# A change to a kernel

A Trainium2 kernel in raw Bass. Each change is traced through the code before it is run; then its result is given, and at the end why.

## The inputs

From the reference program:

~~~python
D_MODEL = 1024
BATCH = 1
SEQ = 1024
DEPTH = 2
DEC_BATCH = 8
DEC_SEQ = 4
PAST_LEN = 8192
PAGE_SIZE = 128
HEAD_DIM = 64
A_HEADS = 8
A_KV_HEADS = 2
CMP_LEN = 32
CMP_STRIDE = 16
CMP_HID = 128
SEL_BLOCK = 64
N_SEL = 16
SWA_WIN = 512
B_HEADS = 4
DILATIONS = ((128, 1), (512, 4), (2048, 16))
C_HEADS = 16
C_KV_HEADS = 4
NUM_BUCKETS = 32
MAX_DISTANCE = 2048
Q_BLOCK = 128
RMS_EPS = 1e-6
NEG = -1e30
TINY = 1e-30
FORCE = 1e9
N_EVEN = (DEPTH + 1) // 2
N_ODD = DEPTH // 2
A_WIDTH = A_HEADS * HEAD_DIM
B_WIDTH = B_HEADS * HEAD_DIM
C_WIDTH = C_HEADS * HEAD_DIM
KV_A = A_KV_HEADS * HEAD_DIM
KV_C = C_KV_HEADS * HEAD_DIM
BIAS_HEADS = A_HEADS + len(DILATIONS) * B_HEADS
EVEN_SIZES = (A_WIDTH, 2 * KV_A, 2 * KV_A, 2 * KV_A, 3 * A_HEADS, A_WIDTH) + (3 * B_WIDTH,) * len(DILATIONS) + (B_WIDTH,)
ODD_SIZES = (C_WIDTH, KV_C, KV_C, C_HEADS, C_WIDTH)
EVEN_IN = sum(EVEN_SIZES)
ODD_IN = sum(ODD_SIZES)
F32 = jnp.float32
kernel_name = 'nsa_dilated_fox_hybrid_step'
def setup_inputs(seed: int = 0) -> dict:
    key = jax.random.key(seed)
    keys = iter(jax.random.split(key, 32))
    n_pages = PAST_LEN // PAGE_SIZE
    n_pool = (5 * DEC_BATCH * n_pages + 3) // 4
    def nrm(shape, scale=1.0):
        return scale * jax.random.normal(next(keys), shape, F32)
    page_table = jax.random.permutation(next(keys), n_pool)[:DEC_BATCH * n_pages].reshape(DEC_BATCH, n_pages).astype(jnp.int32)
    return {
        'x_prompt': nrm((BATCH, SEQ, D_MODEL)),
        'x_sample': nrm((DEC_BATCH, DEC_SEQ, D_MODEL)),
        'cache_nsa': nrm((N_EVEN, n_pool, PAGE_SIZE, 4, A_KV_HEADS, HEAD_DIM)),
        'cache_nsa_win': nrm((N_EVEN, DEC_BATCH, min(SWA_WIN, PAST_LEN), 2, A_KV_HEADS, HEAD_DIM)),
        'cache_dil_w128': nrm((N_EVEN, DEC_BATCH, min(DILATIONS[0][0], PAST_LEN), 2, B_HEADS, HEAD_DIM)),
        'cache_dil_w512': nrm((N_EVEN, DEC_BATCH, min(DILATIONS[1][0], PAST_LEN), 2, B_HEADS, HEAD_DIM)),
        'cache_dil_w2048': nrm((N_EVEN, DEC_BATCH, min(DILATIONS[2][0], PAST_LEN), 2, B_HEADS, HEAD_DIM)),
        'cache_fox': nrm((N_ODD, n_pool, PAGE_SIZE, 2, C_KV_HEADS, HEAD_DIM)),
        'cache_fox_logf': jax.nn.log_sigmoid(2.0 + nrm((N_ODD, n_pool, PAGE_SIZE, C_HEADS))),
        'page_table': page_table,
        'rel_bias': nrm((NUM_BUCKETS, BIAS_HEADS), 0.5),
        'norm_e': 1.0 + nrm((N_EVEN, D_MODEL), 0.05),
        'w_in_e': nrm((N_EVEN, D_MODEL, EVEN_IN), D_MODEL ** -0.5),
        'cmp_pe': nrm((N_EVEN, 2, CMP_LEN, HEAD_DIM), 0.1),
        'cmp_w1': nrm((N_EVEN, 2, CMP_LEN * HEAD_DIM, CMP_HID), (CMP_LEN * HEAD_DIM) ** -0.5),
        'cmp_w2': nrm((N_EVEN, 2, CMP_HID, HEAD_DIM), CMP_HID ** -0.5),
        'w_out_e': nrm((N_EVEN, A_WIDTH + B_WIDTH, D_MODEL), (A_WIDTH + B_WIDTH) ** -0.5),
        'norm_o': 1.0 + nrm((N_ODD, D_MODEL), 0.05),
        'w_in_o': nrm((N_ODD, D_MODEL, ODD_IN), D_MODEL ** -0.5),
        'b_f': 2.0 + nrm((N_ODD, C_HEADS), 0.1),
        'w_out_o': nrm((N_ODD, C_WIDTH, D_MODEL), C_WIDTH ** -0.5),
        'norm_f': 1.0 + nrm((D_MODEL,), 0.05),
    }
def setup_inputs(seed=0):
    import zlib
    import numpy as np
    out = dict(_drawn_inputs(seed))
    spreads = {}
    factors = {'cache_nsa': 3.221, 'cmp_pe': 4.245}
    for name, (base, spread) in spreads.items():
        noise = np.random.default_rng([zlib.crc32(name.encode()), seed]).standard_normal(out[name].shape)
        drawn = base * np.exp(spread * noise) if base else spread * noise
        out[name] = jnp.asarray(drawn.astype(out[name].dtype))
    for name, factor in factors.items():
        out[name] = (out[name] * factor).astype(out[name].dtype)
    return out
~~~

## The kernel

This version passes the check below. Parts that the changes do not touch are left out, as marked.

~~~python
import math
from contextlib import ExitStack, contextmanager
import numpy as np
import concourse.bass as bass
from concourse import mybir
F32 = mybir.dt.float32
ALU = mybir.AluOpType
ACT = mybir.ActivationFunctionType
AX = mybir.AxisListType
ds = bass.ds
D_MODEL = 1024
SEQ = 1024
DEC_BATCH = 8
# ... lines 14 to 21 left out
CMP_LEN, CMP_STRIDE, CMP_HID = 32, 16, 128
# ... lines 23 to 28 left out
N_ALL = SEQ + N_TOK
TILES = SEQ // 128
BIAS_HEADS = A_HEADS + 3 * B_HEADS
N_PAGES = PAST // PAGE
# ... lines 33 to 40 left out
CMP_OUT = [(8 * N_PAGES - 1), (SEQ // CMP_STRIDE - 1)]
# ... lines 42 to 123 left out
    for src, dst in ((E.cache_nsa_win, E.o_win_sample), (E.cache_dil_w128, E.o_dil0_sample), (E.cache_dil_w512, E.o_dil1_sample),
                     (E.cache_dil_w2048, E.o_dil2_sample)):
# ... lines 126 to 139 left out
def project(nc, E, name, sources, gain, weights, out, width, chunks, tail, with_chunk=None, beside=None):
    KT = D_MODEL // 128
    XS, WS = 4, 3
    cuts = [(c * width, width) for c in range(chunks)] + ([(chunks * width, tail)] if tail else [])
    NC = len(cuts)
    NT = TILES + 1
    size = lambda t: 128 if t < TILES else N_TOK
    with ExitStack() as s:
        sb = lambda n, sh, d=F32: s.enter_context(nc.sbuf_tensor(f"{name}_{n}", sh, d))
        sem = s.enter_context(signals(nc, name))
        PS = E.PS
        xT = sb("xT", [128, KT, N_ALL])
# ... lines 152 to 158 left out
        (sumsq, mean, root, normed, turned, xt_done, prod, evac, g_in, junk) = map(sem, (
            "sumsq", "mean", "root", "normed", "turned", "xt_done", "prod", "evac", "g_in", "junk"))
        x_in = [sem(f"x_in{i}") for i in range(XS)]
        w_in = [sem(f"w_in{i}") for i in range(WS)]
        stored = [sem(f"stored{t}") for t in range(NT)]
# ... lines 164 to 169 left out
        with nc.Block() as block:
# ... lines 171 to 226 left out
                def hold(signal, value_):
                    if value_ > 0:
                        dve.wait_ge(signal, value_)
                        dve.sem_inc(junk, 1)
# ... lines 231 to 267 left out
            def _(pe):
                def hold(signal, value_):
                    if value_ > 0:
                        pe.wait_ge(signal, value_)
                        pe.sem_inc(junk, 1)
                def turn(i):
                    n = size(i)
                    hold(normed, i + 1)
                    hold(xt_done, i)
                    for k in range(KT):
                        last = nc.tensor.transpose(PS[:, k * n:(k + 1) * n], xn[0:n, i % 2, k * 128:(k + 1) * 128], E.ident[0:n, 0:n])
                    last.then_inc(turned, 1)
# ... lines 280 to 301 left out
class Gates:
    NP = DEC_BATCH // 2
    STEPS = 9
    CHUNK, NT = FC // 368, TILES + 1
# ... lines 306 to 315 left out
        self.nc, self.E, self.junk = nc, E, junk
        self.table = sb("table", [128, self.NP], mybir.dt.int32)
        self.after, self.after2 = sb("after", [128, 128]), sb("after2", [128, 128])
# ... lines 319 to 325 left out
        nc, E = self.nc, self.E
# ... lines 327 to 359 left out
        nc, E = self.nc, self.E
        w, x = job // self.STEPS, job % self.STEPS
        def hold(signal, value_):
            if value_ > 0:
                pe.wait_ge(signal, value_)
                pe.sem_inc(self.junk, 1)
# ... lines 366 to 404 left out
        V, E = self.nc.vector, self.E
        w, x = job // self.STEPS, job % self.STEPS
        def hold(signal, value_):
            if value_ > 0:
                dve.wait_ge(signal, value_)
                dve.sem_inc(self.junk, 1)
# ... lines 411 to 458 left out
        V = self.nc.vector
# ... lines 460 to 463 left out
        nc, E = self.nc, self.E
# ... lines 465 to 483 left out
        self.nc, self.E, self.junk = nc, E, junk
# ... lines 485 to 490 left out
        E = self.E
        pool.dma_start(self.oh[:], E.c_oh_rows).then_inc(self.oh_in, 16)
        pool.dma_start(self.ohc[:], E.c_oh_cmp_p[:, 0:60]).then_inc(self.ohc_in, 16)
        at = 0
        for k, _, nh in self.KINDS:
# ... lines 496 to 506 left out
        nc, E = self.nc, self.E
        def hold(signal, value_):
            if value_ > 0:
                pe.wait_ge(signal, value_)
                pe.sem_inc(self.junk, 1)
# ... lines 512 to 527 left out
        V, E = self.nc.vector, self.E
# ... lines 529 to 537 left out
        elif job in (19, 23):
# ... lines 539 to 545 left out
def prompt_pairs(nc, E, name, pairs):
    NPAIR = len(pairs)
    with ExitStack() as s:
        sb = lambda n, sh: s.enter_context(nc.sbuf_tensor(f"{name}_{n}", sh, F32))
        sem = s.enter_context(signals(nc, name))
        PS = E.PS
# ... lines 552 to 558 left out
        S = sb("S", [128, 4, 2, 1024])
# ... lines 560 to 565 left out
        (score, s_free, limit, prob, turned, value, oT_ok, fin_mm, fin_ok, stored, junk, prep_mm, prep_ok, masked, rd_ok) = map(sem, (
            "score", "s_free", "limit", "prob", "turned", "value", "oT_ok", "fin_mm", "fin_ok", "stored", "junk", "prep_mm", "prep_ok",
            "masked", "rd_ok"))
        copied = [sem("copied0"), sem("copied1")]
# ... lines 570 to 576 left out
        units, unit_at = [], []
# ... lines 578 to 629 left out
        with nc.Block() as block:
# ... lines 631 to 704 left out
            def _(pe):
# ... lines 706 to 711 left out
                def hold(signal, value_):
                    if fresh(signal, value_):
                        pe.wait_ge(signal, value_)
                        pe.sem_inc(junk, 1)
# ... lines 716 to 757 left out
                def turn(i):
                    p, n = steps[i]
                    kw = KW[p]
                    at = -1
                    for g, _, places in groups(i):
                        hold(copied[g % 2], g // 2)
                        for x, (h, j) in enumerate(places):
                            if h != at:
                                wait(prob, 2 * i + h + 1)
                                at = h
                            last = nc.tensor.transpose(t_at(g, kw, 128 * x, 128 * x + 128), S[:, i % 4, h, j * kw:j * kw + kw], E.ident[:])
                        last.then_inc(turned, 1)
# ... lines 770 to 787 left out
                def finish(p, half):
                    bank6()
                    done["fin"] += 1
                    wait(oT_ok, 2 * p + half + 1)
                    for i in range(4):
                        last = nc.tensor.transpose(PS[:, PREP + 128 * i:PREP + 128 * i + 128], oT[:, half, 128 * i:128 * i + 128], E.ident[:])
                    last.then_inc(fin_mm, 1)
# ... lines 795 to 816 left out
            def _(dve):
# ... lines 818 to 824 left out
                def hold(signal, value_):
                    if fresh(signal, value_):
                        dve.wait_ge(signal, value_)
                        dve.sem_inc(junk, 1)
# ... lines 829 to 831 left out
                def limits(i):
# ... lines 833 to 873 left out
                    for x in range(parts - 1):
                        V.tensor_tensor(m, m, m2[:, x].unsqueeze(2), ALU.max)
                        dve.drain()
                    V.tensor_scalar(st[:, i % 4].unsqueeze(2), m, -1.0, -0.1 * NEG, ALU.mult, ALU.min).then_inc(limit, 1)
                def copies(i):
                    p, n = steps[i]
                    for g, x, places in groups(i):
                        if g % 2:
                            dve.wait_ge(turned, g + 1)
                            n = 128 * len(places)
                            V.tensor_copy(pT[0:KW[p], i % 2, 128 * x:128 * x + n], t_at(g, KW[p], 0, n)).then_inc(copied[1], 1)
                def finish(p, half):
                    u = p % 2
                    x = o[:, u, 4 * half:4 * half + 4]
                    hold(fin_mm, 2 * p + half + 1)
                    V.tensor_scalar(rd[:], x[:, :, :, HD + 1], TINY, None, ALU.max)
                    dve.drain()
                    V.reciprocal(rd[:], rd[:])
                    dve.drain()
                    V.tensor_tensor(x[:, :, :, 0:HD], PS[:, PREP:PREP + 512].rearrange("p (n h d) -> p n h d", n=4, h=2),
                                    rd[:].unsqueeze(3).to_broadcast([128, 4, 2, HD]), ALU.mult).then_inc(fin_ok, 1)
                for i in range(3):
                    limits(i)
                for i, (p, n) in enumerate(steps):
                    copies(i)
                    if i + 3 < len(steps):
                        limits(i + 3)
                    if n == 6:
                        finish(p, 0)
                    if p and n == 2:
                        finish(p - 1, 1)
                finish(NPAIR - 1, 1)
            @block.scalar
            def _(act):
                def prepare(p, j):
                    kind, x = preps[p][j]
                    u = p % 2
                    if kind == "f" and p >= 2:
                        act.wait_ge(s_free, unit_at[TILES * (p - 1)])
                        act.sem_inc(junk, 1)
                    act.wait_ge(prep_mm, prep_at[p] + j + 1)
                    if kind == "q":
                        nc.scalar.activation(qT[:, u, 512 * x:512 * x + 512], PS[:, PREP:PREP + 512], ACT.Copy, scale=SCALE).then_inc(prep_ok, 1)
                    elif kind == "k":
# ... lines 918 to 922 left out
                def probs(i):
                    p, n = steps[i]
                    act.wait_ge(limit, i + 1)
                    for h in range(2):
                        x = S[:, i % 4, h, 0:length[i]]
                        nc.scalar.activation(x, x, ACT.Exp, bias=st[:, i % 4, h:h + 1], accum_out=o[:, p % 2, n, h, HD + 1:HD + 2]).then_inc(prob, 1)
                def copies(i):
                    p, n = steps[i]
                    for g, x, places in groups(i):
                        if g % 2 == 0:
                            act.wait_ge(turned, g + 1)
                            n = 128 * len(places)
                            nc.scalar.activation(pT[0:KW[p], i % 2, 128 * x:128 * x + n], t_at(g, KW[p], 0, n), ACT.Copy).then_inc(copied[0], 1)
                def half_out(p, half):
                    if p:
                        act.wait_ge(fin_mm, 2 * p + half - 1)
                        act.sem_inc(junk, 1)
                    act.wait_ge(value, 2 * p + half + 1)
                    nc.scalar.activation(oT[:, half], PS[:, OUT:OUT + 512], ACT.Copy).then_inc(oT_ok, 1)
# ... lines 942 to 945 left out
                for i, (p, n) in enumerate(steps):
                    early, late = prep_slots(p + 1, n)
                    copies(i)
# ... lines 949 to 952 left out
                    if n == 4:
                        half_out(p, 0)
                    if p and n == 0:
                        half_out(p - 1, 1)
                    for j in late:
                        prepare(p + 1, j)
# ... lines 959 to 989 stand in the diff
        zero_out = sem("zero_out")
# ... lines 991 to 1001 stand in the diff
            u, q = source[n]
# ... lines 1003 to 1009 stand in the diff
            else:
                at = 32 * h + 8 * q
                _, pages = nc.values_load_multi_w_load_instructions(E.page_table[b:b + 1, at:at + 8], engines=(eng.engine,),
                                                                    min_val=0, max_val=N_POOL - 1,
                                                                    skip_runtime_bounds_check_because="the page table names pages of the pool")
                for i in range(8):
# ... lines 1016 to 1038 stand in the diff
                    for u in range(NU):
                        if n in (first_group[min(u + 3, NU)] + 3, first_group[min(u + 3, NU)] + 4):
                            store(sp, u)
                for u in range(NU - 3, NU):
# ... lines 1043 to 1056 stand in the diff
            def _(pe):
                def hold(signal, value_):
# ... lines 1059 to 1068 stand in the diff
                        hold(copied[l], k - 1)
                    for l in range(2):
                        for i in range(4):
# ... lines 1072 to 1126 stand in the diff
                def hold(signal, value_):
# ... lines 1128 to 1215 stand in the diff
    OUTS = (E.OA[0], E.OA[2], E.OB[1], E.OB[2], E.OB[0])
    BK = (None, None, 1, 2, 0)
    kind = lambda x: KINDS[x // 2]
    keys_of = lambda x: 512 if x < 4 else 128
    heads = lambda x: 8 if x < 4 else 4
    width = lambda x: 128 if x < 4 else 256
    groups_of = lambda x: 2 if kind(x) in ("b1", "b2") else 1
    first_group = [4 * sum(groups_of(y) for y in range(x)) for x in range(NX + 1)]
    n_loads = lambda x: 2 if kind(x) == "cmp" else 1
    fills = lambda x, n: sum(n_loads(y) for y in range(n % KS, x + 1, KS))
    with ExitStack() as s:
        sb = lambda n, sh: s.enter_context(nc.sbuf_tensor(f"{name}_{n}", sh, F32))
        sem = s.enter_context(signals(nc, name))
        PS = E.PS
        kv = sb("kv", [128, KS, 4, 2048])
# ... lines 1231 to 1241 left out
        (ra_in, rw_in, rb_in, ohc_in, ohw_in, ohb_in, c_in, zeroed, paired, tabs_ok, rows_mm, q_ok, tab_mm, tab_ok, sn_mm, sn_ok, junk) = map(sem, (
            "ra_in", "rw_in", "rb_in", "ohc_in", "ohw_in", "ohb_in", "c_in", "zeroed", "paired", "tabs_ok", "rows_mm", "q_ok", "tab_mm",
            "tab_ok", "sn_mm", "sn_ok", "junk"))
        (turned, scored, s_free, maxed, expd, pt_mm, pt_ok, valued, fin, imp_mm, a_ok, sum_mm, ranked, picked) = map(sem, (
            "turned", "scored", "s_free", "maxed", "expd", "pt_mm", "pt_ok", "valued", "fin", "imp_mm", "a_ok", "sum_mm", "ranked", "picked"))
        tcopied, stored = ([sem(f"{n}{i}") for i in range(2)] for n in ("tcopied", "stored"))
        kv_in = [[sem(f"kv_in{n}_{j}") for j in range(4)] for n in range(KS)]
        caches = {"b0": E.cache_dil_w128, "b1": E.cache_dil_w512, "b2": E.cache_dil_w2048}
        def load(eng, x, j):
# ... lines 1251 to 1254 left out
            if k == "cmp":
                eng.dma_start(t[:, 0:512], E.kc_s[b].rearrange("(p i) w -> p (i w)", p=128)).then_inc(signal, 16)
                eng.dma_start(t[:, 512:1024], E.vc_s[b].rearrange("(p i) w -> p (i w)", p=128)).then_inc(signal, 16)
            elif k == "win":
                eng.dma_start(t[:, 0:1024], E.cache_nsa_win[0, b].rearrange("(p i) x g d -> p (i x g d)", p=128)).then_inc(signal, 16)
            elif k == "b0":
# ... lines 1261 to 1271 left out
        with ExitStack() as s2:
# ... lines 1273 to 1276 left out
            with nc.Block() as block:
# ... lines 1278 to 1286 left out
                def _(pool):
                    nc.gpsimd.memset(qa[:], 0.0)
                    nc.gpsimd.memset(qb[:], 0.0)
                    nc.gpsimd.memset(qt[:], 0.0).then_inc(zeroed, 1)
# ... lines 1291 to 1293 left out
                    nc.gpsimd.memset(pTm[:], 0.0).then_inc(zeroed, 1)
# ... lines 1295 to 1304 left out
                    def hold(signal, value_):
                        pe.wait_ge(signal, value_)
                        pe.sem_inc(junk, 1)
# ... lines 1308 to 1348 left out
                def _(dve):
                    V = nc.vector
                    def hold(signal, value_):
                        dve.wait_ge(signal, value_)
                        dve.sem_inc(junk, 1)
# ... lines 1354 to 1366 left out
                    for g in range(2):
# ... lines 1368 to 1370 left out
                        for k in range(3):
                            for p in range(2):
                                n = 128 + 32 * (2 * k + p)
                                src, c = PS[d, n:n + 32].rearrange("d (b t) -> d b t", t=4), 8 * p + 4 * g
# ... lines 1375 to 1392 left out
        S = sb("S", [128, 2, NN + 512])
        pT = sb("pT", [128, 2, 512])
        def evict(eng, x, js, e):
            G = groups_of(x)
            for j in js:
                for p in range(G):
                    n = first_group[x] + j * G + p
                    if n % 2 == e:
# ... lines 1401 to 1405 left out
                        dst, ps = kT[:, x % 2, j, 512 * p:512 * p + w], PS[:, 512 * e:512 * e + w]
                        last = nc.vector.tensor_copy(dst, ps) if e else nc.scalar.activation(dst, ps, ACT.Copy)
                        last.then_inc(tcopied[e], 1)
        with nc.Block() as block:
# ... lines 1410 to 1440 left out
                def hold(signal, value_):
                    if fresh(signal, value_):
                        pe.wait_ge(signal, value_)
                        pe.sem_inc(junk, 1)
# ... lines 1445 to 1528 left out
            def _(dve):
                V = nc.vector
                def hold(signal, value_):
                    if value_ > 0:
                        dve.wait_ge(signal, value_)
                        dve.sem_inc(junk, 1)
                def limits(x):
# ... lines 1536 to 1538 left out
                    bias = table[:, x // 2] if x < 4 else table_b[:, BK[x // 2]]
# ... lines 1540 to 1564 left out
                def finish(x):
                    e, H, at = x % 2, width(x) // 64, 3072 + 512 * (x % 2)
                    hold(valued, x + 1)
                    dve.drain()
                    last = V.tensor_scalar(o[:, e, 0:HD], PS[:, at:at + HD], rg[:, e, 0:1], None, ALU.mult)
                    for h in range(1, H):
                        dve.drain()
                        last = V.scalar_tensor_tensor(o[:, e, 0:HD], PS[:, at + 64 * h:at + 64 * h + 64], rg[:, e, h:h + 1], o[:, e, 0:HD], ALU.mult, ALU.add)
                    last.then_inc(fin, 1)
                    if kind(x) == "cmp":
                        hold(imp_mm, x + 1)
                        V.tensor_scalar(A[:, x, :], PS[:, 2560:2689], rd[:, e:e + 1], None, ALU.mult).then_inc(a_ok, 1)
# ... lines 1577 to 1627 left out
def paged_attention(nc, E, name, src, q0, P, new_kv, pages_of, column, out, fox, PG, US):
# ... lines 1629 to 1638 left out
    with ExitStack() as s:
        sb = lambda n, sh: s.enter_context(nc.sbuf_tensor(f"{name}_{n}", sh, F32))
        sem = s.enter_context(signals(nc, name))
        PS = E.PS
        kv = sb("kv", [128, US, PG, 2 * W])
        kT = sb("kT", [128, P, 4, KW])
        S = sb("S", [128, 2, P, KW])
# ... lines 1646 to 1662 left out
        (valued, turned, scored, s_free, maxed, expd, pt_mm, pt_ok, o_ok, m1, t1, m2, t2, m3, m4, m5, combined, fin, junk, zeroed) = map(sem, (
            "valued", "turned", "scored", "s_free", "maxed", "expd", "pt_mm", "pt_ok", "o_ok", "m1", "t1", "m2", "t2", "m3", "m4", "m5",
            "combined", "fin", "junk", "zeroed"))
        tcopied, stored, dec_in = ([sem(f"{n}{i}") for i in range(2)] for n in ("tcopied", "stored", "dec_in"))
# ... lines 1667 to 1728 left out
                    def hold(signal, value_):
                        pe.wait_ge(signal, value_)
                        pe.sem_inc(junk, 1)
# ... lines 1732 to 1778 left out
                    def hold(signal, value_):
                        dve.wait_ge(signal, value_)
                        dve.sem_inc(junk, 1)
# ... lines 1782 to 1855 left out
        def t_bank(n):
            at = (0, 512, 2560)[n % 3]
            return PS[:, at:at + 512]
        def evict(eng, r, j, e):
            n = 4 * r + j
            if n % 2 == e:
                eng.wait_ge(turned, n + 1)
                dst, ps = kT[:, :, j, :], t_bank(n).rearrange("k (p n) -> k p n", p=P)
# ... lines 1864 to 1867 left out
        with nc.Block() as block:
# ... lines 1869 to 1881 left out
            def _(pe):
# ... lines 1883 to 1888 left out
                def hold(signal, value_):
                    if fresh(signal, value_):
                        pe.wait_ge(signal, value_)
                        pe.sem_inc(junk, 1)
# ... lines 1893 to 1895 left out
                def turn(r, j):
                    n = 4 * r + j
                    hold(kv_in[n % US], 16 * PG * (n // US + 1))
                    if n >= 3:
                        wait(tcopied[(n - 3) % 2], (n - 3) // 2 + 1)
                    for p in range(P):
                        for i in range(PG):
                            at = KW * p + 128 * i
                            last = nc.tensor.transpose(t_bank(n)[:, at:at + 128], kv[:, n % US, i, p * 128:p * 128 + 128], E.ident[:])
                    last.then_inc(turned, 1)
# ... lines 1906 to 1979 left out
                def hold(signal, value_):
                    if fresh(signal, value_):
                        dve.wait_ge(signal, value_)
                        dve.sem_inc(junk, 1)
# ... lines 1984 to 2110 left out
def mix(nc, E, name, even, weights, x_of, out_of, gain):
    KT = weights.shape[0] // 128
    WZ = KT * 128
    NT = TILES + 1
    IN = 4
    size = lambda i: 128 if i < TILES else N_TOK
    with ExitStack() as s:
        sb = lambda n, sh: s.enter_context(nc.sbuf_tensor(f"{name}_{n}", sh, F32))
        sem = s.enter_context(signals(nc, name))
        PS = E.PS
# ... lines 2121 to 2138 left out
        (g_in, tanh_ok, wsub, wexp, weight, part_b, mixed_ok, turned, mT_ok, prod, y_ok, sumsq, mean, root, normed, silu_ok, junk) = map(sem, (
            "g_in", "tanh_ok", "wsub", "wexp", "weight", "part_b", "mixed_ok", "turned", "mT_ok", "prod", "y_ok", "sumsq", "mean", "root",
            "normed", "silu_ok", "junk"))
        loaded = [sem(f"loaded{i}") for i in range(IN)]
        stored = [sem(f"stored{i}") for i in range(2)]
        w_in = [sem(f"w_in{k}") for k in range(KT)]
# ... lines 2145 to 2284 left out
                def hold(signal, value_):
                    dve.wait_ge(signal, value_)
                    dve.sem_inc(junk, 1)
# ... lines 2288 to 2364 left out
                def hold(signal, value_):
                    if value_ > 0:
                        pe.wait_ge(signal, value_)
                        pe.sem_inc(junk, 1)
                def turn(i):
                    n = size(i)
                    hold(mixed_ok, i + 1)
                    if even:
                        hold(part_b, 4 * (i + 1))
                    hold(mT_ok, i - 1)
                    for k in range(KT):
                        at = 1024 * (i % 2) + k * 128
                        last = nc.tensor.transpose(PS[:, at:at + n], mixed[0:n, i % 2, k * 128:k * 128 + 128], E.ident[0:n, 0:n])
                    last.then_inc(turned, 1)
# ... lines 2379 to 2397 left out
def load_constants(nc, E, s):
    sb = lambda n, sh: s.enter_context(nc.sbuf_tensor(n, sh, F32))
    E.PS = s.enter_context(nc.psum_tensor("PS", [128, 4096], F32))
    E.ident, E.flip, E.causal, E.same_half = (sb(n, [128, 128]) for n in ("ident", "flip", "causal", "same_half"))
    E.tabx = sb("tabx", [33, BIAS_HEADS])
    E.ones = sb("ones", [128, 128])
    E.halves = sb("halves", [2, 128])
    E.spread = sb("spread", [8, 128])
    E.group_of = sb("group_of", [64, 4])
    E.half_of = sb("half_of", [64, 4])
    E.c_all = sb("c_all", [128, TILES, C_HEADS])
    cin, table = s.enter_context(nc.semaphore("constants_in")), s.enter_context(nc.semaphore("table_in"))
    E.states = s.enter_context(nc.semaphore("states"))
# ... lines 2411 to 2426 left out
    E.HE, E.HO = dram("HE", (N_ALL, EVEN_IN)), dram("HO", (N_ALL, ODD_IN))
    E.rows = dram("bias_rows", (29, 1152))
    E.cmp_rows = dram("cmp_rows", (8, 128, 120))
    E.kc_p, E.vc_p = dram("kc_p", (CMP_OUT[1] + 1, 128)), dram("vc_p", (CMP_OUT[1] + 1, 128))
    E.kc_s, E.vc_s = dram("kc_s", (DEC_BATCH, CMP_OUT[0] + 1, 128)), dram("vc_s", (DEC_BATCH, CMP_OUT[0] + 1, 128))
    E.decay = dram("decay", (DEC_BATCH, C_HEADS, PAST))
    E.new_bias = dram("new_bias", (N_TOK, C_HEADS * 4))
    E.neg_c = dram("neg_c", (C_HEADS, SEQ))
    E.OA = [dram(f"OA{i}", (N_ALL, A_HEADS * OW)) for i in range(3)]
    E.OB = [dram(f"OB{i}", (N_ALL, B_HEADS * OW)) for i in range(3)]
    E.OC = dram("OC", (N_ALL, C_HEADS * OW))
    E.select = dram("select", (DEC_BATCH, 8, 2 * N_PAGES))
    E.H1 = dram("H1", (N_ALL, D_MODEL))
def pair(kind, src, q, k, v, out, o, bias, first, kv, shared, order=1):
# ... lines 2441 to 2443 left out
    for name, kind, k0, v0, out, bias, first in (("cmp", "cmp", 0, 0, E.OA[0], 0, lambda n: n),
                                                 ("win", "rows", KWIN, VWIN, E.OA[2], 0, lambda n: max(0, n - 4)),
                                                 ("sel", "rows", KSEL, VSEL, E.OA[1], 8, lambda n: 0)):
# ... lines 2447 to 2450 left out
        at = B0 + 768 * g
# ... lines 2452 to 2497 left out
    E, arrays = Env(), {}
# ... lines 2499 to 2501 left out
        E.__dict__[name] = nc.dram_tensor(f"in_{name}", a.shape, mybir.dt.from_np(a.dtype), kind="ExternalInput").ap()
# ... lines 2503 to 2511 left out
~~~

## The check

Each version is built for the chip and then run in the instruction-level simulator with its race detector on. The run must end, and the outputs must be finite and agree with the reference within bounds. A version can fail by a data race, a semaphore race, a deadlock, NaN or inf, wrong values, a read of memory that it has not written, or a refusal by the build. The simulator fills memory that was never written with NaN and refuses most reads of bytes that still belong to an earlier tile.

## Change 1, to the kernel above

~~~diff
--- before.py
+++ after.py
@@ -959,31 +959,39 @@
                 half_out(NPAIR - 1, 1)
 def compress(nc, E, name):
     SLOTS = 6
-    units = [(None, 0, 1, CMP_OUT[1])] + [(b, h, 4, 255 + h) for b in range(DEC_BATCH) for h in range(2)]
+    units = [(None, 0, 1, 32)] + [(b, h, 4, 128) for b in range(DEC_BATCH) for h in range(2)]
     NU = len(units)
+    NX = 2 * NU
+    rounds_of = lambda u: units[u][2] if u < NU else 0
     first_group = [sum(x[2] for x in units[:u]) for u in range(NU + 1)]
     source = [(u, q) for u in range(NU) for q in range(units[u][2])]
     n_dma = [4 if units[u][0] is None else 8 for u, q in source]
     landed = lambda n: 16 * sum(n_dma[x] for x in range(n + 1) if x % SLOTS == n % SLOTS)
-    chunks = lambda u: 64 * units[u][2]
-    start = lambda u: 0 if units[u][1] else 1
+    turn_no = lambda u, kv, q: 2 * first_group[u] + kv * units[u][2] + q
+    all_turns = lambda x: turn_no(x // 2, x % 2, units[x // 2][2])
+    ODD, EVEN = 0, 1
+    E_CHUNK, O_CHUNK = 0, 1
+    PE_AT = 32
     pages_of = E.cache_nsa[0].rearrange("n p x g d -> n p (x g d)")
     with ExitStack() as s:
         sb = lambda n, sh: s.enter_context(nc.sbuf_tensor(f"{name}_{n}", sh, F32))
         sem = s.enter_context(signals(nc, name))
         PS = E.PS
         pairs = sb("pairs", [128, SLOTS, 4, 2, 256])
-        xT = sb("xT", [128, 2, 2, 2, 8, 257])
-        w1 = sb("w1", [128, 2, 16, CMP_HID])
+        xT = sb("xT", [128, 2, 2, 2, 2, 8, 128])
+        xd = sb("xd", [128, 2, 2, 2, 8, 128])
+        w1 = sb("w1", [128, 2, 3, 8, CMP_HID])
         w2 = sb("w2", [CMP_HID, 2, HD])
-        pe_rows, pe_T = sb("pe_rows", [32, 128]), sb("pe_T", [128, 32])
-        pb, hb = sb("pb", [128, 2]), sb("hb", [128, 2])
-        th, xb = sb("th", [128, 2, 2, 256]), sb("xb", [128, 2, 2, 256])
-        hid = sb("hid", [128, 2, 2, 256])
+        pe_rows = sb("pe_rows", [32, 128])
+        pb = sb("pb", [128, 2])
+        both = sb("both", [128, 2, 2, 2, 129])
+        th, xb = sb("th", [128, 2, 2, 2, 128]), sb("xb", [128, 2, 2, 2, 128])
+        hid = sb("hid", [128, 2, 2, 2, 128])
         res = sb("res", [128, 2, 2, 2, 128])
         zero = sb("zero", [DEC_BATCH, 128])
-        (w_in, w2_in, pe_in, ready, setup, turned, hidden, tanh_ok, x_ok, silu, out_mm, made, junk, zeroed) = map(sem, (
-            "w_in", "w2_in", "pe_in", "ready", "setup", "turned", "hidden", "tanh_ok", "x_ok", "silu", "out_mm", "made", "junk", "zeroed"))
+        (w_in, w2_in, pe_in, ready, setup, turned, hidden, tanh_ok, x_ok, silu, out_mm, made, junk, zeroed, diff_ok, both_mm, both_ok, pb_ok) = map(sem, (
+            "w_in", "w2_in", "pe_in", "ready", "setup", "turned", "hidden", "tanh_ok", "x_ok", "silu", "out_mm", "made", "junk", "zeroed",
+            "diff_ok", "both_mm", "both_ok", "pb_ok"))
         copied = [sem(f"copied{l}") for l in range(2)]
         p_in = [sem(f"p_in{x}") for x in range(SLOTS)]
         stored = [sem(f"stored{x}") for x in range(2)]
@@ -991,11 +999,11 @@
         def t_bank(k, l):
             return 1024 * (k % 2) + 512 * l
         def copy_turned(eng, u, q, kv, l):
-            k = 2 * (first_group[u] + q) + kv
+            k = turn_no(u, kv, q)
             eng.wait_ge(turned, k + 1)
             for g in range(2):
-                dst = xT[64 * l:64 * l + 64, u % 2, kv, g, :, 1 + 64 * q:65 + 64 * q]
-                x = PS[64 * g:64 * g + 64, t_bank(k, l):t_bank(k, l) + 512].rearrange("p (n l) -> p l n", l=8)
+                dst = xT[64 * l:64 * l + 64, u % 2, kv, g, :, :, 32 * q:32 * q + 32].rearrange("p e l n -> p l e n")
+                x = PS[64 * g:64 * g + 64, t_bank(k, l):t_bank(k, l) + 512].rearrange("p (n e l) -> p l e n", e=2, l=8)
                 last = nc.vector.tensor_copy(dst, x) if l else nc.scalar.activation(dst, x, ACT.Copy)
             last.then_inc(copied[l], 1)
         def load(eng, n):
@@ -1003,7 +1011,8 @@
             b, h = units[u][0], units[u][1]
             x = n % SLOTS
             if n >= SLOTS:
-                eng.wait_ge(turned, 2 * (n - SLOTS) + 2)
+                v, r = source[n - SLOTS]
+                eng.wait_ge(turned, turn_no(v, 1, r) + 1)
             if b is None:
                 for i in range(4):
                     eng.dma_start(pairs[:, x, i], E.HE[256 * i:256 * i + 256, KCMP:KCMP + 256].rearrange("(p l) w -> p l w", l=2)).then_inc(p_in[x], 16)
@@ -1016,23 +1025,26 @@
                     eng.dma_start(pairs[64 * (i % 2):64 * (i % 2) + 64, x, i // 2],
                                   pages_of[ds(pages[i], 1), :, 0:256].rearrange("x (p l) w -> (x p) l w", l=2)).then_inc(p_in[x], 16)
         def store(eng, u):
-            b, h, _, NK = units[u]
+            b, h, _, n = units[u]
             for kv in range(2):
                 eng.wait_ge(made, 2 * u + kv + 1)
-                dst = (E.kc_p, E.vc_p)[kv] if b is None else (E.kc_s, E.vc_s)[kv][b]
-                at = 255 * h
-                for i in range(2):
-                    n = min(128, NK - 128 * i)
-                    if n > 0:
-                        eng.dma_start(dst[at + 128 * i:at + 128 * i + n], res[0:n, u % 2, kv, i]).then_inc(stored[u % 2], 16)
-        def hidden_ps(x, w):
-            v = PS[:, 2048 + 512 * (x % 2):2560 + 512 * (x % 2)].rearrange("p (g n) -> p g n", g=2)
-            return v[:, :, 0:w]
+                dst = ((E.kc_p, E.vc_p)[kv] if b is None else (E.kc_s, E.vc_s)[kv][b]).rearrange("(i two) w -> i two w", two=2)
+                at = 128 * h
+                eng.dma_start(dst[at:at + n, 0], res[0:n, u % 2, kv, EVEN]).then_inc(stored[u % 2], 16)
+                a = 0 if h else 1
+                eng.dma_start(dst[at - 1 + a:at - 1 + n, 1], res[a:n, u % 2, kv, ODD]).then_inc(stored[u % 2], 16)
+        def hidden_ps(x):
+            return PS[:, 2048 + 512 * (x % 2):2560 + 512 * (x % 2)].rearrange("p (w g n) -> p w g n", w=2, g=2)
+        def both_ps(x):
+            at = 3072 + 512 * (x % 2) + 256
+            return PS[:, at:at + 256].rearrange("p (g n) -> p g n", g=2)
         with nc.Block() as block:
             @block.sync
             def _(sp):
-                sp.dma_start(w1[:], E.cmp_w1[0].rearrange("k (c p) h -> p k c h", p=128)).then_inc(w_in, 16)
                 sp.dma_start(pe_rows[:], E.cmp_pe[0].rearrange("k (c l) d -> (k c) (l d)", l=2)).then_inc(pe_in, 16)
+                for k in range(2):
+                    for f in range(2):
+                        sp.dma_start(w1[:, k, 2 * f], E.cmp_w1[0, k, 1024 * f:1024 * f + 1024].rearrange("(c p) h -> p c h", p=128)).then_inc(w_in, 16)
                 for n in range(0, len(source), 2):
                     if n:
                         load(sp, n)
@@ -1043,14 +1055,14 @@
                     store(sp, u)
                 sp.wait_ge(zero_out, 32)
                 for x in range(2):
-                    sp.wait_ge(stored[x], sum(32 if units[u][0] is None else 64 for u in range(NU) if u % 2 == x))
+                    sp.wait_ge(stored[x], sum(64 for u in range(NU) if u % 2 == x))
             @block.gpsimd
             def _(pool):
                 nc.gpsimd.memset(zero[:], 0.0).then_inc(zeroed, 1)
                 pool.wait_ge(zeroed, 1)
                 for o in (E.kc_s, E.vc_s):
                     pool.dma_start(o[:, CMP_OUT[0]], zero[:]).then_inc(zero_out, 16)
-                pool.wait_ge(w_in, 16)
+                pool.wait_ge(w_in, 64)
                 for n in range(1, len(source), 2):
                     load(pool, n)
             @block.tensor
@@ -1059,10 +1071,9 @@
                     if value_ > 0:
                         pe.wait_ge(signal, value_)
                         pe.sem_inc(junk, 1)
-                def turn(u, j):
-                    q, kv = j // 2, j % 2
+                def turn(u, kv, q):
                     n = first_group[u] + q
-                    k = 2 * n + kv
+                    k = turn_no(u, kv, q)
                     if kv == 0:
                         hold(p_in[n % SLOTS], landed(n))
                     for l in range(2):
@@ -1072,55 +1083,51 @@
                             at = t_bank(k, l) + 128 * i
                             last = nc.tensor.transpose(PS[:, at:at + 128], pairs[:, n % SLOTS, i, l, kv * 128:kv * 128 + 128], E.ident[:])
                     last.then_inc(turned, 1)
-                def out_layer(u, kv):
-                    x = 2 * u + kv
-                    NK = units[u][3]
+                def out_layer(x):
+                    u, kv = x // 2, x % 2
+                    n = units[u][3]
                     hold(silu, x + 1)
+                    for w in range(2):
+                        for g in range(2):
+                            at = 3072 + 512 * kv + 128 * w + 64 * g
+                            last = nc.tensor.matmul(PS[0:n, at:at + 64], hid[:, kv, w, g, 0:n], w2[:, kv, :], start=True, stop=True)
+                    last.then_inc(out_mm, 1)
+                def hidden_layer(x):
+                    u, kv = x // 2, x % 2
+                    n = units[u][3]
+                    m = n if u else PE_AT + 1
+                    turns = {6 * q + 2: q for q in range(rounds_of(u + 1))}
+                    for l in range(2):
+                        hold(copied[l], all_turns(x))
                     hold(made, x - 1)
-                    for i in range(2):
-                        n = min(128, NK - 128 * i)
-                        for g in range(2):
-                            if n > 0:
-                                at = 3072 + 512 * kv + 128 * i + 64 * g
-                                last = nc.tensor.matmul(PS[0:n, at:at + 64], hid[:, kv, g, 128 * i:128 * i + n], w2[:, kv, :], start=True, stop=True)
-                    last.then_inc(out_mm, 1)
-                def hidden_layers(u):
-                    NK = units[u][3]
-                    a = start(u)
-                    after = {8 * j + 1: j for j in range(2 * units[u + 1][2])} if u + 1 < NU else {}
-                    for kv in range(2):
-                        x = 2 * u + kv
-                        for l in range(2):
-                            hold(copied[l], 2 * first_group[u + 1] - 1 + kv)
-                        hold(tanh_ok, x - 1)
-                        hold(x_ok, x - 1)
-                        for g in range(2):
-                            for c in range(16):
-                                at = a + c // 8
-                                last = nc.tensor.matmul(hidden_ps(x, NK)[:, g], w1[:, kv, c, :], xT[:, u % 2, kv, g, c % 8, at:at + NK],
-                                                        start=(c == 0), stop=(c == 15))
-                                if g == 1 and c == 15:
-                                    last.then_inc(hidden, 1)
-                                j = after.get(32 * kv + 16 * g + c)
-                                if j is not None:
-                                    turn(u + 1, j)
-                            if g == 0 and x:
-                                out_layer((x - 1) // 2, (x - 1) % 2)
+                    for c in range(24):
+                        f, l = c // 8, c % 8
+                        if c == 8:
+                            hold(diff_ok, x + 1)
+                            hold(x_ok, x - 1)
+                        if f == 0:
+                            dst, weight, src = both_ps(x)[:, :, 0:n], 1, xT[:, u % 2, kv, :, O_CHUNK, l, 0:n]
+                        elif f == 1:
+                            dst, weight, src = hidden_ps(x)[:, EVEN, :, 0:m], 0, xd[:, kv, EVEN, :, l, 0:m]
+                        else:
+                            dst, weight, src = hidden_ps(x)[:, ODD, :, 0:m], 2, xd[:, kv, ODD, :, l, 0:m]
+                        last = nc.tensor.matmul(dst, w1[:, kv, weight, l, :], src, start=(l == 0), stop=(l == 7))
+                        if c == 7:
+                            last.then_inc(both_mm, 1)
+                        if c == 23:
+                            last.then_inc(hidden, 1)
+                        if c in turns:
+                            turn(u + 1, kv, turns[c])
+                        if c == 15 and x:
+                            out_layer(x - 1)
                 pe.wait_ge(pe_in, 16)
                 nc.tensor.transpose(PS[:, 2048:2080], pe_rows[:], E.ident[0:32, 0:32]).then_inc(setup, 1)
-                turn(0, 0)
-                turn(0, 1)
-                hold(w_in, 16)
+                turn(0, 0, 0)
+                turn(0, 1, 0)
                 hold(ready, 1)
-                for kv in range(2):
-                    for c in range(16):
-                        last = nc.tensor.matmul(PS[:, 3072 + 512 * kv:3073 + 512 * kv], w1[:, kv, c, :],
-                                                pe_T[:, kv * 16 + c:kv * 16 + c + 1], start=(c == 0), stop=(c == 15))
-                last.then_inc(setup, 1)
-                hold(ready, 2)
-                for u in range(NU):
-                    hidden_layers(u)
-                out_layer(NU - 1, 1)
+                for x in range(NX):
+                    hidden_layer(x)
+                out_layer(NX - 1)
             @block.vector
             def _(dve):
                 V = nc.vector
@@ -1128,88 +1135,125 @@
                     if value_ > 0:
                         dve.wait_ge(signal, value_)
                         dve.sem_inc(junk, 1)
-                def finish(x):
+                def even_differences(x):
                     u, kv = x // 2, x % 2
-                    NK = units[u][3]
-                    if x >= 0:
-                        hold(tanh_ok, x + 1)
-                        V.tensor_scalar(xb[:, kv, :, 0:NK], hidden_ps(x, NK), pb[:, kv:kv + 1], None, ALU.add).then_inc(x_ok, 1)
-                        hold(out_mm, x - 1)
+                    n = units[u][3]
+                    hold(copied[0], all_turns(x))
+                    hold(hidden, x - 1)
+                    dve.drain()
+                    V.tensor_tensor(xd[:, kv, EVEN, :, :, 0:n], xT[:, u % 2, kv, :, E_CHUNK, :, 0:n], xT[:, u % 2, kv, :, O_CHUNK, :, 0:n], ALU.subtract)
+                def odd_differences(x):
+                    u, kv = x // 2, x % 2
+                    h, n = units[u][1], units[u][3]
+                    if h:
+                        V.tensor_tensor(xd[:, kv, ODD, :, :, 0:1], xT[:, u % 2, kv, :, E_CHUNK, :, 0:1], xT[:, 1 - u % 2, kv, :, O_CHUNK, :, 127:128], ALU.subtract)
+                    V.tensor_tensor(xd[:, kv, ODD, :, :, 1:n], xT[:, u % 2, kv, :, E_CHUNK, :, 1:n], xT[:, u % 2, kv, :, O_CHUNK, :, 0:n - 1], ALU.subtract).then_inc(diff_ok, 1)
+                def join(x):
+                    u, kv = x // 2, x % 2
+                    n = units[u][3]
+                    hold(hidden, x + 1)
+                    if u == 0:
+                        V.tensor_copy(pb[:, kv:kv + 1], hidden_ps(x)[:, EVEN, 0, PE_AT:PE_AT + 1])
                         dve.drain()
-                        V.scalar_tensor_tensor(hid[:, kv, :, 0:NK], th[:, kv, :, 0:NK], 1.0, xb[:, kv, :, 0:NK], ALU.add, ALU.mult).then_inc(silu, 1)
+                        V.tensor_tensor(pb[:, kv:kv + 1], pb[:, kv:kv + 1], hidden_ps(x)[:, ODD, 0, PE_AT:PE_AT + 1], ALU.add).then_inc(pb_ok, 1)
+                    hold(both_ok, x + 1)
+                    v = both[:, u % 2, kv]
+                    shifted = bass.AP(v.tensor, v.offset, [v.ap[0], [1, 2], [129, 2], [1, n]])
+                    V.tensor_tensor(xb[:, kv, :, :, 0:n], hidden_ps(x)[:, :, :, 0:n], shifted, ALU.add).then_inc(x_ok, 1)
+                def activate(x):
+                    u, kv = x // 2, x % 2
+                    n = units[u][3]
+                    hold(tanh_ok, x + 1)
+                    hold(out_mm, x - 1)
+                    dve.drain()
+                    V.scalar_tensor_tensor(hid[:, kv, :, :, 0:n], th[:, kv, :, :, 0:n], 1.0, xb[:, kv, :, :, 0:n], ALU.add, ALU.mult).then_inc(silu, 1)
                 def leave(x):
                     u, kv = x // 2, x % 2
-                    NK = units[u][3]
+                    n = units[u][3]
                     if u >= 2 and kv == 0:
-                        hold(stored[u % 2], 16 * sum(2 if units[y][0] is None else 4 for y in range(u) if y % 2 == u % 2))
+                        hold(stored[u % 2], 64 * (u // 2))
                     hold(out_mm, x + 1)
-                    n = min(128, NK)
-                    m = NK - 128
                     at = 3072 + 512 * kv
-                    last = V.tensor_copy(res[0:n, u % 2, kv, 0], PS[0:n, at:at + 128])
-                    if m > 0:
-                        last = V.tensor_copy(res[0:m, u % 2, kv, 1], PS[0:m, at + 128:at + 256])
-                    last.then_inc(made, 1)
-                def copies(u, j):
-                    if j == 0 and units[u][1]:
-                        hold(copied[0], 2 * first_group[u])
-                        hold(turned, 2 * first_group[u] + 1)
-                        dve.drain()
-                        V.tensor_copy(xT[:, u % 2, :, :, :, 0:1], xT[:, 1 - u % 2, :, :, :, 256:257])
-                    copy_turned(dve, u, j // 2, j % 2, 1)
+                    V.tensor_copy(res[0:n, u % 2, kv].rearrange("p w n -> p (w n)"), PS[0:n, at:at + 256]).then_inc(made, 1)
+                def copies(u, kv, q):
+                    if q < rounds_of(u):
+                        copy_turned(dve, u, q, kv, 1)
+                V.memset(xd[:, :, ODD, :, :, 0:1], 0.0)
+                V.memset(both[:, :, :, :, 0:1], 0.0)
+                hold(setup, 1)
+                for kv in range(2):
+                    for half, w in ((0, EVEN), (1, ODD)):
+                        at = 2048 + 16 * kv + 8 * half
+                        V.tensor_copy(xd[:, kv, w, :, :, PE_AT], PS[:, at:at + 8].unsqueeze(1).to_broadcast([128, 2, 8]))
+                copies(0, 0, 0)
+                copies(0, 1, 0)
+                even_differences(0)
+                odd_differences(0)
                 hold(w2_in, 16)
-                hold(setup, 1)
-                V.tensor_copy(pe_T[:], PS[:, 2048:2080])
                 V.tensor_scalar(w2[:], w2[:], 0.5, None, ALU.mult)
-                dve.drain().then_inc(ready, 1)
-                copies(0, 0)
-                copies(0, 1)
-                hold(setup, 2)
-                for kv in range(2):
-                    V.tensor_copy(pb[:, kv:kv + 1], PS[:, 3072 + 512 * kv:3073 + 512 * kv])
-                dve.drain()
-                V.tensor_scalar(hb[:], pb[:], 0.5, None, ALU.mult)
-                dve.drain().then_inc(ready, 1)
-                for u in range(NU):
-                    last = u + 1 == NU
-                    J = 0 if last else 2 * units[u + 1][2]
-                    for kv in range(2):
-                        x = 2 * u + kv
-                        for j in range(4 * kv, 4 * kv + 4):
-                            if j < J:
-                                copies(u + 1, j)
-                            if j % 4 == 0 and x:
-                                finish(x - 1)
-                            if j % 4 == 2 and x:
-                                leave(x - 1)
-                finish(2 * NU - 1)
-                leave(2 * NU - 1)
+                hold(w_in, 64)
+                V.tensor_tensor(w1[:, :, 1], w1[:, :, 0], w1[:, :, 2], ALU.add).then_inc(ready, 1)
+                for x in range(NX):
+                    u, kv = x // 2, x % 2
+                    if x:
+                        join(x - 1)
+                    if x + 1 < NX:
+                        even_differences(x + 1)
+                    if x:
+                        activate(x - 1)
+                    copies(u + 1, kv, 0)
+                    if x + 1 < NX:
+                        odd_differences(x + 1)
+                    copies(u + 1, kv, 1)
+                    if x:
+                        leave(x - 1)
+                    copies(u + 1, kv, 2)
+                    copies(u + 1, kv, 3)
+                join(NX - 1)
+                activate(NX - 1)
+                leave(NX - 1)
             @block.scalar
             def _(act):
                 load(act, 0)
                 act.dma_start(w2[:], E.cmp_w2[0].rearrange("k h d -> h k d")).then_inc(w2_in, 16)
                 def curve(x):
                     u, kv = x // 2, x % 2
-                    NK = units[u][3]
+                    n = units[u][3]
                     if x >= 2:
                         act.wait_ge(silu, x - 1)
                         act.sem_inc(junk, 1)
-                    act.wait_ge(hidden, x + 1)
-                    nc.scalar.activation(th[:, kv, :, 0:NK], hidden_ps(x, NK), ACT.Tanh, bias=hb[:, kv:kv + 1], scale=0.5).then_inc(tanh_ok, 1)
-                copy_turned(act, 0, 0, 0, 0)
-                copy_turned(act, 0, 0, 1, 0)
-                act.wait_ge(ready, 2)
-                act.sem_inc(junk, 1)
-                for u in range(NU):
-                    J = 0 if u + 1 == NU else 2 * units[u + 1][2]
-                    for kv in range(2):
-                        x = 2 * u + kv
-                        for j in range(4 * kv, 4 * kv + 4):
-                            if j < J:
-                                copy_turned(act, u + 1, j // 2, j % 2, 0)
-                            if j % 4 == 0 and x:
-                                curve(x - 1)
-                curve(2 * NU - 1)
+                    act.wait_ge(x_ok, x + 1)
+                    nc.scalar.activation(th[:, kv, :, :, 0:n], xb[:, kv, :, :, 0:n], ACT.Tanh, scale=0.5).then_inc(tanh_ok, 1)
+                def take_both(x):
+                    u, kv = x // 2, x % 2
+                    h, n = units[u][1], units[u][3]
+                    if u == 0:
+                        act.wait_ge(pb_ok, kv + 1)
+                        act.sem_inc(junk, 1)
+                    if x >= 2:
+                        act.wait_ge(x_ok, x - 1)
+                        act.sem_inc(junk, 1)
+                    act.wait_ge(both_mm, x + 1)
+                    if u and not h:
+                        nc.scalar.activation(both[:, 1 - u % 2, kv, :, 0:1], both_ps(x)[:, :, n - 1:n], ACT.Identity, bias=pb[:, kv:kv + 1])
+                    nc.scalar.activation(both[:, u % 2, kv, :, 1:1 + n], both_ps(x)[:, :, 0:n], ACT.Identity, bias=pb[:, kv:kv + 1]).then_inc(both_ok, 1)
+                def copies(u, kv, q):
+                    if q < rounds_of(u):
+                        copy_turned(act, u, q, kv, 0)
+                copies(0, 0, 0)
+                copies(0, 1, 0)
+                for x in range(NX):
+                    u, kv = x // 2, x % 2
+                    if x:
+                        curve(x - 1)
+                    copies(u + 1, kv, 0)
+                    if u:
+                        take_both(x)
+                    for q in range(1, 4):
+                        copies(u + 1, kv, q)
+                    if not u:
+                        take_both(x)
+                curve(NX - 1)
 def small_attentions(nc, E, name):
     KS, NX, NN = 3, 10, 32
     KINDS = ("cmp", "win", "b1", "b2", "b0")
~~~

### Trace

1. Inventory, in diff order.
   - Units: output counts 32 and 128; `turn_no` and `all_turns` count kv-major.
   - Buffers: `xT` is resplit by chunk parity; `xd` and `both` are new; `w1` has three planes; `pe_T` and `hb` go. Four signals are new.
   - `copy_turned`, `load`: new turn numbers. `store`: interleaved rows, 64 counts per unit.
   - PSUM: `hidden_ps` in banks 4/5; `both_ps` in the upper halves of banks 6/7, beside the out layer.
   - Queues: four `w1` DMAs, and `w_in` waits of 64.
   - PE: 24 matmuls per job. DVE: differences, join, activate, leave. ACT: tanh of `xb`, and `take_both`.

2. Is the algebra right? Even output: w0·(E[n]−O[n]) + (w0+w1)·O[n] = w0·E[n]+w1·O[n]. Odd position n: w1·(E[n]−O[n−1]) + (w0+w1)·O[n−1] = w0·O[n−1]+w1·E[n], which is output 2n−1. `w1[:, k, 2 * f]` holds rows 1024f onward, and plane 1 is the sum. `shifted` steps 1 for w, so ODD=0 takes `both[n]` (chunk n−1) and EVEN=1 takes `both[n+1]` (chunk n). These agree.

3. Are the positional terms right? The transpose yields 32 columns, 16 per kv. Columns 0..7 go to `xd` EVEN at 32, and 8..15 to ODD. For u=0, m=33, so both products reach PSUM column 32, and join sums them into `pb`. The bias enters `both` once, including the carried column. The tanh form is (tanh(x/2)+1)·x with `w2` halved. It holds.

4. Rows stored: the prompt even DMA writes rows 0..62 even. Its odd DMA takes `res[1:32]` to `dst[0:31, 1]`, rows 1..61. Decode h=0 gives evens 0..254 and odds 1..253. h=1 gives evens 256..510 and `dst[127:255, 1]`, rows 255..509. Row 511 is the pool's zero row. Prompt row 63 was outside the old 63-row store too. Every output row is covered once.

5. Turn counts: u=0 gives `all_turns(0)`=1 and `all_turns(1)`=2. u=1 has `first_group` 1, so kv0 ends at 6 and kv1 at 10. PE makes turns at c=2, 8, 14, 20 of job x for unit u+1 and the same kv, numbers 2..5 then 6..9. ACT and DVE copy in that order. Layout: 512 transpose columns are (n=32, e=2, l=8), and four rounds fill 128 positions.

6. Can loads stall? Group n waits for the kv1 turn of n−6. For unit U that group is in U−1 (q≥2) or U−2, both turned before U's turns begin. Store(u) sits after even load n=4u+12, and leave(2u) needs store(u−2) behind load 4u+4. That load waits for group 4u−2, unit u q=1, turned in job 2u−1. Unit 13 (NU−4) is stored at n=64, and the last three after the loop. Each parity adds 64 per unit, matching `64 * (u // 2)`.

7. Can the first jobs deadlock? DVE fills `xd`, then increments `ready`. PE job 0 reaches c=23 using copies of unit 1, which DVE and ACT make in iteration 0. ACT then waits for `pb_ok`. DVE's `join(0)` needs only `hidden` 1 before it increments `pb_ok`, then waits for `both_ok`, which ACT supplies. Job 1 repeats this with `pb_ok` 2. At x=2 ACT runs `curve(1)`, one copy, then `take_both(2)` on `both_mm` 3, set at c=7 before any new DVE result is required. Out layer x−1 at c=15 needs `activate(x-1)`, which precedes that iteration's copies. At the last job there are no turns and the tail calls close it.

8. Is the h=1 boundary column overwritten too soon? `odd_differences(x)` reads column 127 of the other slot. PE's turn q=0 at c=2 is before the `diff_ok` wait, and ACT's copy of it overwrites columns 0:32 of that slot and kv. Those bytes are disjoint from 127. Turn q=3, which writes 96..127, follows `hold(diff_ok, x + 1)`. DVE's own copies for this kv come after the read in program order, and its q=3 copy waits for that turn. The suspicion closes.

9. Do the new scratch buffers race? `even_differences(x)` waits for `hidden` x−1, so job x−2 has finished reading `xd[kv]`. Its drain follows DVE's own `xT` copies, and `copied[0]` covers ACT's half. `both` column 0 of slot 0 is written at odd u after `x_ok` x−1, meaning `join(x-2)` has read it; unit u+1 reads it after a later `both_ok`. Slot 1 column 0 stays at memset zero and feeds an unstored row only. `th` is freed by `silu`, `hid` by `out_mm`, and `xb` by the `tanh_ok` wait in activate for ACT's read and by the drain in the next activate for DVE's own.

10. PSUM banks: `both_ps(x)` shares bank 6+x%2 with out layer x−2. `hold(made, x - 1)` comes after leave(x−2), itself after join(x−2) waited for ACT's read. Out layer x−1 targets the other bank, and its `silu` wait implies `take_both(x-1)` is finished. The removed `made` wait in the out layer is covered by the job's own. Banks 4/5 are reused after `x_ok` x−1, and ACT no longer reads them. The Trainium skill's PSUM page says a first matmul clears bits over the bank, not data. The both, EVEN and ODD groups each finish before another starts in their bank, so no partial sum is lost.

11. Removed `w_in` wait on PE: DVE waits for 64, makes plane 1, then increments `ready`, which PE holds. `w2` scaling precedes it on DVE. `pb` is drained between its two writes, and ACT waits for `pb_ok` before using it as bias.

12. Legality: differences have three free dims; matmul moves at most 256 columns; PSUM writes are fp32; at most one PSUM input per DVE instruction. The strided memset of `xd` keeps one mergeable pair (g, l). SBUF: `xT` 65536, `xd` 32768, `w1` 24576, `pairs` 49152, `both` 4128, three work buffers 12288, `res` 4096, small 1544 give 194088; constants add about 4.2 KB, below 208 KiB.

13. Forecast: no step leaves a fault standing. The riskiest access is the column-127 read while the next unit's copies arrive, closed by `hold(diff_ok, x + 1)` ahead of turns q≥1. Residual doubt rests on fp32 rounding of the differences and on unprinted lines. A pass is expected.

Verdict before the run: it passes the check (chance of passing: 84 in 100).

### Result

The version passed the check. It also gave the right result on a Trainium2 chip.

## Why change 1 passed

A near version failed with a data race:

~~~text
PsumBankConflict: PSUM bank conflict (core 0): PE WRITE(PS) and the earlier DVE READ(PS) both use PSUM bank 6, partitions 0-31, and nothing orders them: the earlier instruction is DVE instruction #169 and engine PE is only synchronized with DVE instructions through #168.
Prior Instruction I-9552 : DVE TensorCopy out=[dt.float32@cmp_res_set:[[1024, 32], [1, 256]]] in=[dt.float32@PS_set+3072:[[4096, 32], [1, 256]]]  update:S[cmp_made]++1
[cut]
~~~

From that version to this one (the hunks that bear on the fault; 3 others are left out):

~~~diff
--- before.py
+++ after.py
@@ -1087,5 +1088,4 @@
                     n = units[u][3]
                     hold(silu, x + 1)
-                    hold(made, x - 1)
                     for w in range(2):
                         for g in range(2):
@@ -1100,5 +1100,5 @@
                     for l in range(2):
                         hold(copied[l], all_turns(x))
-                    hold(both_ok, x - 1)
+                    hold(made, x - 1)
                     for c in range(24):
                         f, l = c // 8, c % 8
~~~

The most fragile place is banks 6 and 7. The new `both_ps(x)` occupies the upper 256 columns of the bank whose lower columns hold out layer x−2. DVE reads those in `leave(x-2)`. `hold(made, x - 1)`, ahead of the first matmul in `hidden_layer`, keeps PE out until that read has finished. It also covers ACT's read, since `leave(x-2)` follows `join(x-2)`, which waited for `both_ok` x−1.

The near version opened the job with `hold(both_ok, x - 1)`. It waited for `made` only inside `out_layer`, after c=15. Its message names DVE I-9552, a TensorCopy of 32 partitions and 256 columns from PS+3072: `leave(0)`. The PE write is unnamed. The writes into bank 6 that the swapped wait leaves open are the c=0..2 matmuls of job 2, into columns 3328 onward; the turn after c=2 holds `copied[1]` 9, a DVE copy made after `leave(0)`. The columns differ but the bank is the same. The deciding rule is in the message, and the Trainium skill's PSUM page agrees: bank and quadrant collide, not addresses.

A second repair may stand among the hunks left out, which are not printed. `copy_turned` puts even chunks at e=0, while `ODD, EVEN = 0, 1` numbers outputs. Indexing `xT` with ODD would take even chunks, which would give wrong values. The passing version has `E_CHUNK, O_CHUNK = 0, 1` for this; whether the near version lacked it is not shown.

The trace in hindsight. Step 10 decided it: it names `leave(x-2)`, the shared bank and the `made` wait. Step 7 is false where it says `both_mm` 3 comes "before any new DVE result is required". Job 2 first holds `made` 1, from `leave(0)` in DVE iteration 1, and its turn after c=2 holds `copied[1]` 9, from the copy that follows `leave(0)` in that iteration. No cycle follows, because `leave(0)` and that copy need only the out layer and turns that PE makes in job 1. Step 2 takes E and O as the right `xT` planes without matching `E_CHUNK` and `O_CHUNK` to the (n, e, l) order that step 5 states; the claim is true but that link was unchecked. Step 12's total of 194088 bytes and step 6's n=64 recount correctly. The result settles the doubts about fp32 rounding and the unprinted lines for the inputs checked.

To carry over. When a change places a new matmul result in spare columns of a PSUM bank already in use, check that every other engine's read of that bank is waited for before the first new write, even though the columns are disjoint. When an axis of a buffer is split by parity, match each index name to the order in which the copy fills it.
